# A change to a kernel

A Trainium2 kernel in raw Bass. Each change is traced through the code before it is run; then its result is given, and at the end why.

## The inputs

From the reference program:

~~~python
D_MODEL = 1024
BATCH = 1
SEQ = 1024
DEPTH = 1
HEAD_DIM = 64
N_Q_HEADS = 8
N_KV_HEADS = 2
GQ = N_Q_HEADS // N_KV_HEADS
WINDOW = 128
BLOCK = 128
ROPE_THETA = 10000.0
D_A = N_Q_HEADS * HEAD_DIM
D_KV = N_KV_HEADS * HEAD_DIM
CHUNK = 128
N_GROUPS = 4
D_B = D_MODEL // 2
GROUP_W = D_B // N_GROUPS
EPS = 1e-6
NEG = -1e30
SPLIT_SIZES = [D_A, D_KV, D_KV, D_A,
               D_B, D_B, D_B,
               2 * D_MODEL]
SPLIT_IDX = [int(s) for s in np.cumsum(SPLIT_SIZES)[:-1]]
D_IN = int(sum(SPLIT_SIZES))
DEPTH_2 = 2
PLE_DIM = 256
N_MIXERS = 2
GLA_HEADS = 4
GLA_KEY_DIM = D_MODEL // 2
GLA_VAL_DIM = D_MODEL
GLA_DK = GLA_KEY_DIM // GLA_HEADS
GLA_DV = GLA_VAL_DIM // GLA_HEADS
GLA_GATE_RANK = 16
GLA_GATE_NORMALIZER = 16.0
GLA_CHUNK = 64
GLA_IN = 2 * GLA_KEY_DIM + 2 * GLA_VAL_DIM + GLA_GATE_RANK
FOX_HEADS = 16
FOX_WIDTH = D_MODEL
FOX_HD = FOX_WIDTH // FOX_HEADS
FOX_BLOCK = 128
FOX_IN = 4 * FOX_WIDTH + FOX_HEADS
N_GLA = (DEPTH_2 + 1) // 2
def setup_inputs(seed=0):
    out = dict(first_inputs(seed))
    for name, value in second_inputs(seed + 1).items():
        if name != "x":
            out[name + "_2"] = value
    return out
def setup_inputs(seed=0):
    import zlib
    import numpy as np
    out = dict(_drawn_inputs(seed))
    spreads = {}
    factors = {'g_post': 2.891,
     'sinks': 8.0,
     'ln_v_g': 7.106,
     'ln_v_b': 8.0,
     'norm_mixer_2': 2.978,
     'gla_b_a_2': 2.836,
     'gla_o_norm_2': 6.101,
     'fox_q_norm_2': 8.0,
     'fox_k_norm_2': 8.0,
     'ple_norm_2': 8.0,
     'final_norm_2': 2.728}
    for name, (base, spread) in spreads.items():
        noise = np.random.default_rng([zlib.crc32(name.encode()), seed]).standard_normal(out[name].shape)
        drawn = base * np.exp(spread * noise) if base else spread * noise
        out[name] = __import__('jax').numpy.asarray(drawn.astype(out[name].dtype))
    for name, factor in factors.items():
        out[name] = (out[name] * factor).astype(out[name].dtype)
    return out
~~~

## The kernel

This version passes the check below. Parts that the changes do not touch are left out, as marked.

~~~python
from contextlib import ExitStack
import numpy as np
import concourse.bass as bass
from concourse import mybir
F32 = mybir.dt.float32
F32R = mybir.dt.float32r
I32 = mybir.dt.int32
ALU = mybir.AluOpType
ACT = mybir.ActivationFunctionType
AX = mybir.AxisListType
P = 128
D = 1024
S = 1024
KC = D // P
NB = S // P
HALF = 512
# ... lines 17 to 20 left out
GLA_HEADS, GLA_RANK = 4, 16
# ... lines 22 to 24 left out
T_PJ, T_WO, T_LR, T_GLA, T_GO, T_PLE0 = 38, 46, 54, 55, 79, 87
T_F, T_FOX, T_FO, T_PLE1, N_TILES = 95, 96, 128, 136, 144
RAW_SLOTS, W_SLOTS = 2, 4
U_Q, U_K, U_V, U_G, U_VB, U_ZA, U_U, U_ZB = 0, 4, 5, 6, 22, 26, 30, 34
# ... lines 29 to 36 stand in the diff
COL = {}
_at = 0
for _name, _n in _COLS:
    COL[_name] = (_at, _n)
    _at += _n
N_COLS = _at
ROW = {"sinks": (0, 8), "ln_g": (8, 512), "ln_b": (520, 512), "b_s": (1032, 512), "b_a": (1544, 512)}
# ... lines 44 to 47 left out
def build(nc, xT, pT, pos, cols, rows, mats, w_ada, w_tiles, ws_t, w_a2, ple_w, outT):
    ctx = ExitStack()
    base = (nc.sbuf_base + 31) // 32 * 32
    KB = 1024
    def sb(name, shape, at, dt=F32):
        return nc.alloc_sbuf_tensor_at(name, shape, dt, offset=base + int(at * KB))
    def sem(name):
        return ctx.enter_context(nc.semaphore(name))
    AH = sb("AH", [P, KC, S], 0, F32R)
    AL = sb("AL", [P, KC, S], 32, F32R)
    Y = sb("Y", [P, KC, S], 64)
    RAW = sb("RAW", [P, RAW_SLOTS, D], 96)
    WH = sb("WH", [P, W_SLOTS, D], 104, F32R)
    WL = sb("WL", [P, W_SLOTS, D], 120, F32R)
    CC = 136
# ... lines 63 to 71 left out
    GG = sb("GG", [P, KC], CC + 0.625)
    CACT = sb("CACT", [P, KC], CC + 0.65625)
    assert CC + 0.6875 <= 144 and N_COLS * 4 <= 480
    X = sb("X", [P, KC, S], 144)
    SQ = sb("SQ", [P, 2, S], 176)
    SQL = sb("SQL", [P, 2, S], 196)
    TN = sb("TN", [P, 2, S], 184)
    RS = sb("RS", [P, S], 192)
    SPARE = sb("SPARE", [P, 1], 206.25)
    RC = sb("RC", [P, NB], 206.5)
# ... lines 82 to 98 left out
    VSH = sb("VSH", [P, 2, 2, P], 184, F32R)
    VSL = sb("VSL", [P, 2, 2, P], 186, F32R)
    PR = sb("PR", [P, 2, 4, 2 * P], 188)
    PTH = sb("PTH", [P, 2, 4 * P], 196, F32R)
    PTL = sb("PTL", [P, 2, 4 * P], 200, F32R)
    SIG = sb("SIG", [P, 2, S], 80)
    NMAX = sb("NMAX", [P, 2, 4], 204)
    NM = sb("NM", [P, 2, 4], 204.0625)
    DEN = sb("DEN", [P, 2, 4], 204.125)
# ... lines 108 to 114 left out
    VNH = sb("VNH", [P, 2, HALF], 164, F32R)
    VNL = sb("VNL", [P, 2, HALF], 168, F32R)
    WSF = sb("WSF", [P, GROUPS, P], 172)
    WSH = sb("WSH", [P, GROUPS, P], 176, F32R)
    WSL = sb("WSL", [P, GROUPS, P], 178, F32R)
# ... lines 120 to 132 left out
    psG = ctx.enter_context(nc.psum_tensor("psG", [P, 4, HALF], F32))
    psA = ctx.enter_context(nc.psum_tensor("psA", [P, 4, HALF], F32))
    def unit(b):
        return psG[:, 2 * b:2 * b + 2, :].rearrange("p a f -> p (a f)")
    def pair(b):
        return psA[:, 2 * b:2 * b + 2, :].rearrange("p a f -> p (a f)")
    def mat(name):
        return MATS[:, MAT[name], :]
    def col(name, j=0):
        return COLS[:, COL[name][0] + j:COL[name][0] + j + 1]
    consts_loaded = sem("consts_loaded")
    x_part = [sem(f"x_part{i}") for i in range(4)]
    x_loaded = sem("x_loaded")
# ... lines 146 to 149 left out
    w_split = sem("w_split")
    tile_begun = sem("tile_begun")
    psum_full = sem("psum_full")
    a_free = sem("a_free")
    psum_free = sem("psum_free")
    a_high = sem("a_high")
    a_ready = sem("a_ready")
    sq_ready = sem("sq_ready")
# ... lines 158 to 164 stand in the diff
    tn_ready = sem("tn_ready")
    dve_step = sem("dve_step")
    act_step = sem("act_step")
    r_ready = sem("r_ready")
    class Chain:
        def __init__(self, eng, s):
            self.eng, self.sem, self.base, self.it, self.per, self.loc = eng, s, 0, 0, 0, 0
        def link(self, ins):
            ins.then_inc(self.sem, 1)
            self.loc += 1
            self.eng.wait_ge(self.sem, self.it * self.per + (self.base + self.loc))
        def loop(self, it, per):
            self.base, self.loc, self.it, self.per = self.base + self.loc, 0, it, per
        def done(self, n):
# ... lines 179 to 216 left out
    x_upd = sem("x_upd")
# ... lines 218 to 238 left out
        def cut(t, turn, i, first=False):
# ... lines 240 to 251 left out
    def three(out, wh, wl, xh, xl, start, stop):
        first = nc.tensor.matmul(out, wh, xh, start=start, stop=False)
        nc.tensor.matmul(out, wh, xl, start=False, stop=False)
        return first, nc.tensor.matmul(out, wl, xh, start=False, stop=stop)
# ... lines 256 to 262 left out
    def gemm(pe, t, u, slot, b, halves=(0, 1), kw=range(KC), ka=range(KC), begun=1, fill=None, free=True, release=False):
        if 0 in halves:
            pe.wait_ge(w_split, t + 1)
            if free:
                pe.wait_ge(psum_free, u - 1)
        mark = Begin(begun)
        def part(h, w, a, first, last):
            ws = slice(w * P, (w + 1) * P)
            xs = slice(h * HALF, (h + 1) * HALF)
            f, l = three(psG[:, 2 * b + h, :], WH[:, slot, ws], WL[:, slot, ws], AH[:, a, xs], AL[:, a, xs], first, last)
            mark.mark(f)
            return l
        kk = list(zip(kw, ka))
        if fill is None and not release:
            for h in halves:
                for n, (w, a) in enumerate(kk):
                    l = part(h, w, a, n == 0, n == len(kk) - 1)
        else:
            for n, (w, a) in enumerate(kk):
                if fill is not None:
                    pe.wait_ge(a_ready, KC * fill + a + 1)
                for h in halves:
                    l = part(h, w, a, n == 0, n == len(kk) - 1)
                if release and n < KC - 1:
                    l.then_inc(a_free, 1)
        if 1 in halves:
            l.then_inc(psum_full, 1)
    def gemm_slices(pe, t, u, slot, b, fill=None, begins=0, free=True):
        mark = Begin(1)
        order = [(h, c) for h in range(2) for c in range(KC)] if fill is None else [(h, c) for c in range(KC) for h in range(2)]
        def cut(h, c):
# ... lines 294 to 299 left out
            ws, xs = slice(c * P, (c + 1) * P), slice(h * HALF, (h + 1) * HALF)
# ... lines 301 to 303 left out
            if (h, c) == order[-1]:
                l.then_inc(psum_full, 1)
        for h, c in order:
            yield lambda h=h, c=c: cut(h, c)
    LAG = 4
    def side_by_side(first, second, fill, free=True):
        one = list(gemm_slices(nc.tensor, *first, fill, 0, free))
        two = list(gemm_slices(nc.tensor, *second, fill, 2 * (KC - LAG), free))
        for n in range(KC + LAG):
            behind = n - LAG
# ... lines 314 to 330 stand in the diff
    def pe_recip(pe, k):
        pe.wait_ge(rc_ready, k + 1)
        for n in range(NB):
            l = nc.tensor.transpose(psA[:, n // 4, (n % 4) * P:(n % 4 + 1) * P], RC[:, n:n + 1].to_broadcast([P, P]), mat("ident"))
        l.then_inc(rs_full, 1)
# ... lines 336 to 338 left out
    def pe_ada_direct(pe, i):
        if i == 0:
            pe.wait_ge(rc_ready, 1)
# ... lines 342 to 351 left out
            l = nc.tensor.matmul(ada_out(i)[0][:, n:n + 1], ASUM[i][:, n * P:(n + 1) * P], mat("ones")[:, 0:1], start=True, stop=True)
# ... lines 353 to 369 left out
            l = nc.tensor.transpose(psA[:, n // 4, (n % 4) * P:(n % 4 + 1) * P], M2[:, n * P:(n + 1) * P], mat("ident"))
        l.then_inc(v_turned, 1)
    def pe_swa(pe):
        def body(it, first, last=False):
            for i in range(4):
# ... lines 375 to 398 left out
                        l = nc.tensor.transpose(psA[:, 2 + hf, j * P:(j + 1) * P], PR[:, i % 2, j, hf * P:(hf + 1) * P], mat("ident"))
# ... lines 400 to 402 left out
                else:
                    pe_tokens(pe, T_VB, U_VB, [2, 3], 1, (0,))
                pe.wait_ge(pt_ready, u + 1)
                for hf in range(2):
                    _, l = three(psA[:, 2, :], VSH[:, i // 2, hf, :], VSL[:, i // 2, hf, :], PTH[:, hf, :], PTL[:, hf, :], hf == 0, hf == 1)
                l.then_inc(o_full, 1)
        gemm(pe, T_G, U_G, T_G % 4, 0, halves=(0,))
        body(0, True)
# ... lines 411 to 427 stand in the diff
                    for c in range(KC):
                        blk, ws = slice(n * P, (n + 1) * P), slice(c * P, (c + 1) * P)
                        wh, wl = WH[:, side, ws], WL[:, side, ws]
                        f, l = three(psG[:, 2 * b + h, s * width:(s + 1) * width], AH[:, c, blk], AL[:, c, blk], wh, wl, c == 0, c == KC - 1)
                        mark.mark(f)
            l.then_inc(psum_full, 1)
    def pe_sgu(pe):
        pe_tokens(pe, T_VB, U_VB, [2, 3], 0, (1,))
# ... lines 436 to 440 left out
    def pe_spatial(pe, j):
        if j == 0:
            pe.wait_ge(ws_ready, 1)
        for n in (2 * j, 2 * j + 1):
# ... lines 445 to 447 left out
            for g in range(GROUPS):
                gs = slice(g * P, (g + 1) * P)
                _, l = three(psA[:, n % 2, gs], VNH[:, n % 2, gs], VNL[:, n % 2, gs], WSH[:, g, :], WSL[:, g, :], True, True)
# ... lines 451 to 460 left out
        def tile(j, i, fill=None):
# ... lines 462 to 466 left out
    def pe_out(pe, t0, u0, fill, begun=0, release=False):
        for j in range(begun, KC):
            gemm(pe, t0 + j, u0 + j, (t0 + j) % 4, (u0 + j) % 2, fill=fill if j == 0 else None, release=release and j == KC - 1)
    def act_table(f):
        nc.scalar.activation(SPARE[:, :], mat("ones")[:, 0:1], f)
    def act_fill(act, f, src, ready, j, shift=None):
        act.wait_ge(ready[0], ready[1])
        if shift is None:
            nc.scalar.activation(AH[:, j, :], src, ACT.Copy).then_inc(a_high, 1)
        else:
# ... lines 477 to 499 stand in the diff
    def act_block1_in(act):
        act.wait_ge(consts_loaded, 48)
        nc.scalar.activation(CACT[:, :], COLS[:, COL["c"][0]:COL["c"][0] + KC], ACT.Silu).then_inc(cact_ready, 1)
        nc.scalar.activation(IDR[:, :], mat("ident"), ACT.Copy).then_inc(r_ready, 1)
        nc.scalar.activation(HIDE[:, :, :], MATS[:, MAT["hide_all"]:MAT["hide_all"] + 3, :], ACT.Copy).then_inc(r_ready, 1)
        for j in range(KC):
            act_squares(act, 0, j, X[:, j, :], (x_part[j // 2], 16))
        act_root(act, 0)
        act.wait_ge(rope_angle, 1)
        nc.scalar.activation(ABSR[:, :], RED[:, :], ACT.Abs).then_inc(act_step, 1)
        act.wait_ge(act_step, 1)
        nc.scalar.activation(COS[:, :], ABSR[:, :], ACT.Sin, bias=col("half_pi"), scale=-1.0).then_inc(rope_ready, 1)
# ... lines 512 to 521 left out
    def act_swa(act):
# ... lines 523 to 532 left out
        def body(it, first, last=False):
            for i in range(4):
# ... lines 535 to 542 left out
                for j in range(4):
                    nc.scalar.activation(PR[:, i % 2, j, :], psA[:, j // 2, (j % 2) * 256:(j % 2 + 1) * 256], ACT.Exp,
                                         bias=NM[:, i % 2, j:j + 1], accum_out=DEN[:, i % 2, j:j + 1])
# ... lines 546 to 572 left out
    def act_sgu(act):
# ... lines 574 to 576 left out
        for name, dst in (("ln_g", LNG[:, :]), ("ln_b", LNB[:, :]), ("b_s", BSB[:, :, :].rearrange("p g f -> p (g f)"))):
            at, n = ROW[name]
# ... lines 579 to 608 left out
    def act_merge(act):
# ... lines 610 to 617 left out
        act_fill(act, 1, Y[:, KC - 1, :], (y_gated, 12), KC - 1)
        with act.Fori(1, 4) as it:
            for b in range(2):
                act.wait_ge(m_ready, it * 2 + (b - 1))
                load(it * 2 + b, b)
        for j in range(KC):
# ... lines 624 to 639 stand in the diff
        dve.wait_ge(consts_loaded, 48)
        link(nc.vector.tensor_scalar(NSINK[:, :], SINK[:, :], -1.0, None, ALU.mult))
        dve.wait_ge(pos_loaded, 16)
        link(nc.vector.tensor_copy(ANG[:, :], POSI[:, :]))
        link(nc.vector.tensor_scalar(ANG[:, :], ANG[:, :], col("inv_freq"), None, ALU.mult))
        magic = 1.5 * 2.0 ** 23
        link(nc.vector.tensor_scalar(TURN[:, :], ANG[:, :], 1.0 / (2 * np.pi), magic, ALU.mult, ALU.add))
        link(nc.vector.tensor_scalar(TURN[:, :], TURN[:, :], -magic, None, ALU.add))
        hi = 6.28125
        mid = float(np.floor((2 * np.pi - hi) * 2 ** 21) / 2 ** 21)
        lo = float(2 * np.pi - hi - mid)
# ... lines 651 to 666 left out
    def dve_ada(dve, i, at):
        dve.wait_ge(ada_done, i + 1)
        b0 = COL["b_ada"][0] + at
# ... lines 670 to 675 left out
    def dve_low(f, j, src):
        nc.vector.wait_ge(a_high, KC * f + j + 1)
        nc.vector.tensor_tensor(AL[:, j, :], src, AH[:, j, :].bitcast(F32), ALU.subtract).then_inc(a_ready, 1)
    def dve_square(dve, k, j):
        dve.wait_ge(sq_ready, KC * k + j + 1)
        if j >= 2:
# ... lines 682 to 690 stand in the diff
        if k:
            dve_rs(dve, k)
        dve.wait_ge(rs_full, k + 1)
        def low(j):
            nc.vector.wait_ge(a_high, KC * f + j + 1)
            if shift is None:
                nc.vector.tensor_tensor(AL[:, j, :], TN[:, j % 2, :], AH[:, j, :].bitcast(F32), ALU.subtract).then_inc(a_ready, 1)
            else:
                nc.vector.scalar_tensor_tensor(AL[:, j, :], TN[:, j % 2, :], shift(j), AH[:, j, :].bitcast(F32),
                                               ALU.add, ALU.subtract).then_inc(a_ready, 1)
        for j in range(KC):
            if j >= 2:
                dve.wait_ge(a_ready, KC * f + j - 1)
            nc.vector.scalar_tensor_tensor(TN[:, j % 2, :], X[:, j, :], gain(j), pair(0), ALU.mult, ALU.mult).then_inc(tn_ready, 1)
            if j:
                dve.wait_ge(tn_ready, KC * n_fill + j)
                low(j - 1)
        dve.wait_ge(tn_ready, KC * n_fill + KC)
        low(KC - 1)
    def dve_rotate(dve, u, scale, dst):
# ... lines 711 to 713 left out
        for q in range(4):
            src, to = slice(32 * q, 32 * q + 32), slice(32 * (q ^ 1), 32 * (q ^ 1) + 32)
# ... lines 716 to 839 left out
    def dve_merge(dve):
        dve.wait_ge(y_gated, 12)
        dve_low(1, KC - 1, Y[:, KC - 1, :])
        def merge(it, b, ahead=0):
# ... lines 844 to 849 left out
            dve.wait_ge(psum_full, j * 2 + (U_PJ + 2))
            nc.vector.tensor_tensor(MB[:, b, :], unit(1), GB[:, b, :], ALU.mult).then_inc(psum_free, 1)
            dve.wait_ge(psum_free, j * 2 + (U_PJ + 2))
            nc.vector.tensor_tensor(Y[:, bass.ds(j, 1), :].rearrange("p a f -> p (a f)"), GA[:, b, :], MB[:, b, :],
                                    ALU.add).then_inc(m_ready, 1)
        with dve.Fori(0, 3) as it:
            for b in range(2):
                merge(it, b)
        merge(3, 0)
        merge(3, 1, KC // 2)
# ... lines 860 to 884 stand in the diff
    GRP = 2 * P
    QIH, QIL = sb("QIH", [P, S], 144, F32R), sb("QIL", [P, S], 148, F32R)
    KIH, KIL = sb("KIH", [P, S], 152, F32R), sb("KIL", [P, S], 156, F32R)
    GVH, GVL = sb("GVH", [P, NB, DV], 160, F32R), sb("GVL", [P, NB, DV], 168, F32R)
    KF = sb("KF", [P, S], 176)
    QF = sb("QF", [P, S], 180)
    DC = sb("DC", [P, S], 184)
    ATL = sb("ATL", [P, S], 184, F32R)
    KTH, KTL = sb("KTH", [P, NB, DK], 188, F32R), sb("KTL", [P, NB, DK], 192, F32R)
# ... lines 894 to 897 left out
    ALR = sb("ALR", [P, S], 207)
    STH, STL = sb("STH", [P, 2, DV], 211, F32R), sb("STL", [P, 2, DV], 213, F32R)
    LAH = sb("LAH", [P, NB, P], 215)
    EX = sb("EX", [P, S], 215)
# ... lines 902 to 906 left out
    PH, PL = sb("PH", [P, 2, S], 64, F32R), sb("PL", [P, 2, S], 72, F32R)
    PWH, PWL = sb("PWH", [P, 2, S], 80, F32R), sb("PWL", [P, 2, S], 88, F32R)
    RSB = sb("RSB", [P, S], 196)
    SG = sb("SG", [P, 2, S], 184)
    parked = sem("parked")
    x_early = sem("x_early")
    x_late = sem("x_late")
    wa_loaded = sem("wa_loaded")
# ... lines 915 to 946 left out
    achain.base = 1
    alink = achain.link
    def gla_units(h):
        first = U_GLA + GLA_UNITS * h
        names = ["k", "v0", "v1"] + (["next_la", "g0", "g1", "next_q"] if h < GLA_HEADS - 1 else ["g0", "g1"])
        u = {n: first + 2 + i for i, n in enumerate(names)}
        u["la"], u["q"] = (gla_units(h - 1)[n] for n in ("next_la", "next_q")) if h else (first, first + 1)
        return u
# ... lines 955 to 957 left out
    GLA_FILL_LAST = [4, 4, 0, 1, 4, 3, 4, 2]
    GLA_FILL_TURN_LAST = {3: 2, 5: 2, 7: 4}
    GLA_BEGUN = 2
# ... lines 961 to 978 stand in the diff
        pe.wait_ge(on_ready, h * 4 + (g + 1))
        for d in range(2):
            for b in range(2):
                at = d * GRP + b * P
                l = nc.tensor.transpose(psA[:, 2 + g % 2, at:at + P], OT[:, b, d * P:(d + 1) * P], mat("ident"))
        l.then_inc(ot_full, 1)
    def pe_gla_head(pe, h):
        u, t = gla_units(h), T_GLA + 6 * h
        more = h + 1 < GLA_HEADS
        pe.wait_ge(psum_free, u["la"] + 1)
        if h:
            pe.wait_ge(st_upd, h * N_ST)
# ... lines 991 to 1000 stand in the diff
        for n in range(NB):
            l = nc.tensor.transpose(psA[:, 2 + n // 4, (n % 4) * P:(n % 4 + 1) * P], KF[:, n * P:(n + 1) * P], mat("ident"))
        l.then_inc(kdt_full, 1)
        pe.wait_ge(qk_ready, h * 2 + 2)
        pe.wait_ge(dc_ready, h + 1)
        for n in range(NB):
            bs = slice(n * P, (n + 1) * P)
            _, l = three(psA[:, n // 4, (n % 4) * P:(n % 4 + 1) * P], KIH[:, bs], KIL[:, bs], QIH[:, bs], QIL[:, bs], True, True)
# ... lines 1009 to 1019 left out
        def fill(n):
            for _ in range(n):
                if queue:
                    queue.pop(0)()
        if not more:
            fill(GLA_AHEAD_LAST)
        def kv(n):
            if n >= 2:
                pe.wait_ge(st_upd, h * N_ST + (n - 1))
            _, l = three(psA[:, n % 2, 0:DV], KTH[:, n, :], KTL[:, n, :], GVH[:, n, :], GVL[:, n, :], True, True)
# ... lines 1030 to 1039 left out
        for n in range(NB):
# ... lines 1041 to 1054 left out
            if n:
                pe.wait_ge(st_ready, h * N_ST + n)
                bs = slice(n * P, (n + 1) * P)
                _, l = three(out(n), QIH[:, bs], QIL[:, bs], STH[:, (n - 1) % 2, :], STL[:, (n - 1) % 2, :], False, n % 2 == 1)
# ... lines 1059 to 1067 left out
    def act_gla_in(act):
        act.wait_ge(x_upd, KC)
        act.dma_start(park, X[:, :, :]).then_inc(parked, 16)
        act.wait_ge(r_ready, 2)
        act.wait_ge(ws_masked, 1)
        act.dma_start(WA2[0:GLA_RANK, :], w_a2).then_inc(wa_loaded, 16)
        at, n = ROW["b_a"]
        act.dma_start(WA2[GLA_RANK:GLA_RANK + 1, :], rows[:, at:at + n]).then_inc(wa_loaded, 16)
    def act_gla(act):
        act.wait_ge(lr_ones, 1)
        act.wait_ge(psum_full, U_LR + 1)
        nc.scalar.activation(ALR[0:GLA_RANK, :], unit(U_LR % 2)[0:GLA_RANK, :], ACT.Copy).then_inc(psum_free, 1)
        act_gla_logits(act, 0)
# ... lines 1081 to 1088 stand in the diff
        u = gla_units(h)
        more = h + 1 < GLA_HEADS
        def buf(x):
            return unit(u[x] % 2)
        act.wait_ge(dc_ready, h + 1)
        nc.scalar.activation(QF[:, :], DC[:, :], ACT.Exp)
        nc.scalar.activation(KF[:, :], DC[:, :], ACT.Exp, scale=-1.0)
        nc.scalar.activation(FE[:, :], FD[:, :], ACT.Exp).then_inc(e_ready, 1)
        act.wait_ge(psum_free, u["q"] + 1)
        nc.scalar.activation(QIH[:, :], QF[:, :], ACT.Copy).then_inc(qh_ready, 1)
        act.wait_ge(psum_free, u["k"] + 1)
        nc.scalar.activation(KIH[:, :], KF[:, :], ACT.Copy).then_inc(kh_ready, 1)
# ... lines 1101 to 1137 left out
    def dve_gla_in(dve):
        nc.vector.memset(ALR[0:GLA_RANK + 1, :], 1.0).then_inc(lr_ones, 1)
    def dve_gla(dve):
        dve.wait_ge(parked, 16)
        dve.wait_ge(a_ready, KC * 4)
        dve_gla_logits(dve, 0)
        for h in range(GLA_HEADS):
            dve_gla_head(dve, h)
    def dve_gla_logits(dve, h):
# ... lines 1147 to 1153 stand in the diff
            dve.wait_ge(psum_free, gla_units(h)["g1"] + 1)
        for d in range(2):
            y = Y[:, 2 * h + d, g * GRP:(g + 1) * GRP]
            l = nc.vector.scalar_tensor_tensor(y, psA[:, 2 + g % 2, d * GRP:(d + 1) * GRP], col("o_gain", d), y, ALU.mult, ALU.mult)
        l.then_inc(og_read, 1)
    def dve_gla_head(dve, h):
        u = gla_units(h)
        more = h + 1 < GLA_HEADS
        def buf(x):
            return unit(u[x] % 2)
        dve.wait_ge(cum_full, h + 1)
        cum = pair(0).rearrange("p (n t) -> p n t", t=P)
        link(nc.vector.tensor_scalar(MID[:, :], cum[:, :, HALF_BLOCK - 1], 1.0, None, ALU.mult))
        link(nc.vector.tensor_tensor(FD[:, :], cum[:, 0:N_ST, P - 1], MID[:, 0:N_ST], ALU.subtract))
        nc.vector.tensor_tensor(FD[:, :], FD[:, :], MID[:, 1:NB], ALU.add)
        nc.vector.tensor_tensor(DC[:, :].rearrange("p (n t) -> p n t", t=P), cum, MID[:, :].unsqueeze(2).to_broadcast([P, NB, P]),
                                ALU.subtract).then_inc(dc_ready, 1)
# ... lines 1171 to 1183 stand in the diff
            dve.wait_ge(vh_ready, h * 2 + (x + 1))
            nc.vector.tensor_tensor(GVL[:, 4 * x:4 * x + 4, :].rearrange("p n f -> p (n f)"), buf(f"v{x}"),
                                    GVH[:, 4 * x:4 * x + 4, :].rearrange("p n f -> p (n f)").bitcast(F32), ALU.subtract).then_inc(psum_free, 1)
        dve.wait_ge(kdth_ready, h + 1)
        nc.vector.tensor_tensor(KTL[:, :, :].rearrange("p n f -> p (n f)"), pair(1),
                                KTH[:, :, :].rearrange("p n f -> p (n f)").bitcast(F32), ALU.subtract).then_inc(kdt_ready, 1)
        dve.wait_ge(at_full, h + 1)
        link(nc.vector.tensor_scalar(ATF[:, :], pair(0), 3e38, -3e38, ALU.min, ALU.max))
        nc.vector.tensor_tensor(ATF[:, :].rearrange("p (n f) -> p n f", f=P), ATF[:, :].rearrange("p (n f) -> p n f", f=P),
                                mat("causal_sum").unsqueeze(1).to_broadcast([P, NB, P]), ALU.mult).then_inc(atf_ready, 1)
# ... lines 1194 to 1197 left out
        def update(n):
            dve.wait_ge(kv_full, h * N_ST + (n + 1))
            new = psA[:, n % 2, 0:DV]
            if n == 0:
                nc.vector.tensor_copy(STF[:, 0, :], new).then_inc(st_upd, 1)
                return
            dve.wait_ge(st_upd, h * N_ST + n)
            if n >= 2:
                dve.wait_ge(st_ready, h * N_ST + (n - 1))
            nc.vector.scalar_tensor_tensor(STF[:, n % 2, :], STF[:, (n - 1) % 2, :], FE[:, n - 1:n], new, ALU.mult, ALU.add).then_inc(st_upd, 1)
        def low(n):
            dve.wait_ge(st_high, h * N_ST + (n + 1))
            nc.vector.scalar_tensor_tensor(STL[:, n % 2, :], STF[:, n % 2, :], FE[:, n:n + 1], STH[:, n % 2, :].bitcast(F32),
                                           ALU.mult, ALU.subtract).then_inc(st_ready, 1)
# ... lines 1212 to 1235 left out
    X_LATE = [slice(7, 8), slice(1, 8, 2)]
# ... lines 1237 to 1240 left out
    def act_mixer_out(act, layer, f, u0, k, y_ready, early):
        for j in range(early, KC):
            act_fill(act, f, Y[:, j, :], y_ready(j), j)
            if j == KC - 1:
                late = X_LATE[layer]
                act.dma_start(X[:, late, :], park[:, late, :]).then_inc(x_late, 16)
        for j in range(KC):
# ... lines 1248 to 1251 left out
            if j in (0, 2):
# ... lines 1253 to 1256 left out
                dst = PWH if j else PH
# ... lines 1258 to 1276 left out
    def dve_mixer_out(dve, layer, f, u0, k, early):
        for j in range(early, KC):
            dve_low(f, j, Y[:, j, :])
        for j in range(KC):
# ... lines 1281 to 1291 left out
            if j in (0, 2):
                n = 2 * layer + j // 2
                high, low = (PWH, PWL) if j else (PH, PL)
# ... lines 1295 to 1300 left out
    def pe_ple(pe, layer, t0, u0, f, k):
        for j in range(KC):
# ... lines 1303 to 1314 left out
            for h in range(2):
                hs = slice(h * HALF, (h + 1) * HALF)
                for c in range(2):
                    _, l = three(psG[:, 2 * b + h, :], PWH[:, c, js], PWL[:, c, js], PH[:, c, hs], PL[:, c, hs], c == 0, c == 1)
# ... lines 1319 to 1339 left out
    def act_root_fill(act, k, n_fill, f, done):
        act_root(act, k)
        act.wait_ge(psum_full, done)
        act_norm_fill(act, k, n_fill, f)
# ... lines 1344 to 1421 left out
        lo = max(n * P, h * HALF)
# ... lines 1423 to 1457 left out
        for cut in v[:4]:
            cut()
        pe_fox_sums(pe, 0, 1)
        for cut in v[4:6]:
# ... lines 1462 to 1468 left out
        for cut in v[6:12]:
            cut()
        pe_fox_spread(pe, 0, 1)
        for cut in v[12:] + gate:
# ... lines 1473 to 1484 left out
        def fill(n, of=queue):
            for _ in range(n):
                if of:
                    of.pop(0)()
# ... lines 1489 to 1545 left out
            l = nc.tensor.transpose(psA[:, n // 4, (n % 4) * P:(n % 4 + 1) * P], VF[:, n * P:(n + 1) * P], mat("ident"))
# ... lines 1547 to 1749 left out
    def dve_fox_pair(dve, p, more):
# ... lines 1751 to 1762 left out
        def low(j):
            r, h, n, lo, w = piece(j)
            dve.wait_ge(ft_high, p * N_P + (j + 1))
            nc.vector.tensor_tensor(FTL[:, j % 2, 0:w], PF[:, j % 2, 0:w], FTH[:, j % 2, 0:w].bitcast(F32), ALU.subtract).then_inc(ft_ready, 1)
# ... lines 1767 to 1838 left out
    def _(sp):
# ... lines 1840 to 1843 left out
    def _(pool):
        pool_stream(pool)
    @block.tensor
    def _(pe):
        pe_block1_in(pe)
        pe_swa(pe)
# ... lines 1850 to 1860 stand in the diff
        pe_sum(pe, 4)
        pe_recip(pe, 4)
        pe_fox(pe)
        pe_out(pe, T_FO, U_FO, 7, FOX_BEGUN, True)
        pe_ple(pe, 1, T_PLE1, U_PLE1, 8, 5)
        pe_sum(pe, 6)
        pe_recip(pe, 6)
    @block.scalar
    def _(act):
        act_block1_in(act)
        act_swa(act)
        act_sgu(act)
# ... lines 1873 to 1882 stand in the diff
        act_fox_in(act)
        act_root_fill(act, 4, 2, 6, U_F)
        act_fox(act)
        act_mixer_out(act, 1, 7, U_FO, 5, lambda j: (fo_read, 4 * (j + 1)), N_FOX_CUT)
        act_ple(act, 1, U_PLE1, 6, 2)
        act_root(act, 6)
    @block.vector
    def _(dve):
        dve_block1_in(dve)
        dve_swa(dve)
        dve_sgu(dve)
# ... lines 1894 to 1901 stand in the diff
        dve_norm_fill(dve, 4, 2, 6, lambda j: col("norm1", j))
        dve_fox(dve)
        dve_mixer_out(dve, 1, 7, U_FO, 5, N_FOX_CUT)
        dve_ple(dve, 1, U_PLE1, 6, 2)
# ... lines 1906 to 1909 left out
def _weight_tiles(x):
# ... lines 1911 to 1913 left out
    at = np.cumsum([0, a, kv, kv, a, HALF, HALF, HALF, 2 * D])
# ... lines 1915 to 1923 left out
    tiles = chunks(paired(q)) + [k, v] + chunks(g) + vb
# ... lines 1925 to 2001 left out
~~~

## The check

Each version is built for the chip and then run in the instruction-level simulator with its race detector on. The run must end, and the outputs must be finite and agree with the reference within bounds. A version can fail by a data race, a semaphore race, a deadlock, NaN or inf, wrong values, a read of memory that it has not written, or a refusal by the build. The simulator fills memory that was never written with NaN and refuses most reads of bytes that still belong to an earlier tile.

## Change 1, to the kernel above

~~~diff
--- before.py
+++ after.py
@@ -29,8 +29,7 @@
 U_PJ, U_WO, U_LR, U_GLA, U_GO, U_PLE0 = 38, 54, 62, 63, 91, 99
 U_F, U_FOX, U_FO, U_PLE1, N_UNITS = 115, 116, 148, 156, 172
 GLA_UNITS = 7
-PE_NORM = 2
-PE_CHUNKS = 4
+SPLIT_NORM = 2
 _COLS = [("g_pre", 8), ("g_post", 8), ("b_ada", 24), ("c", 8), ("norm0", 8), ("norm1", 8), ("ple0", 8),
          ("ple1", 8), ("final", 8), ("o_gain", 2), ("q_gain", 1), ("k_gain", 1), ("b_f", 1),
          ("inv_freq", 1), ("rope_sign", 1), ("eps", 1), ("eps64", 1), ("half_pi", 1)]
@@ -158,7 +157,18 @@
     sq_used = sem("sq_used")
     sum_full = sem("sum_full")
     rms_ready = sem("rms_ready")
-    sq_late = sem("sq_late")
+    wo_full = sem("wo_full")
+    wo_free = sem("wo_free")
+    lo_squares = sem("lo_squares")
+    lo_added = sem("lo_added")
+    lo_sums = sem("lo_sums")
+    lo_root = sem("lo_root")
+    lo_rec = sem("lo_rec")
+    lo_spread = sem("lo_spread")
+    lo_upd = sem("lo_upd")
+    lo_tn = sem("lo_tn")
+    lo_high = sem("lo_high")
+    lo_ready = sem("lo_ready")
     sum_added = sem("sum_added")
     rc_ready = sem("rc_ready")
     rs_full = sem("rs_full")
@@ -314,17 +324,114 @@
             for cut in one[2 * n:2 * n + 2] + (two[2 * behind:2 * behind + 2] if behind >= 0 else []):
                 cut()
     def sq_base(k):
-        return (KC - 1) * k - (KC - 1 - PE_CHUNKS if k > PE_NORM else 0)
+        return (KC - 1) * k + (1 if k > SPLIT_NORM else 0)
     def pe_sums(src, at):
         for n in range(NB):
             l = nc.tensor.matmul(psA[:, 2, at + n:at + n + 1], src[:, n * P:(n + 1) * P], mat("ones")[:, 0:1], start=True, stop=True)
         return l
-    def pe_squares(pe):
-        for j in range(PE_CHUNKS):
-            pe.wait_ge(sq_ready, KC * PE_NORM + j + 1)
-            pe_sums(SQ[:, j % 2, :], NB * j).then_inc(sq_used, 1)
-        pe.wait_ge(sq_late, KC - 1 - PE_CHUNKS)
-        pe_sums(RS, NB * PE_CHUNKS).then_inc(sum_full, 1)
+    LO, HI = slice(0, HALF), slice(HALF, S)
+    WHOLE = KC // 2
+    def pe_half_sums(src, h, at):
+        for n in range(NB // 2):
+            s = (NB // 2 * h + n) * P
+            l = nc.tensor.matmul(psA[:, 2, at + n:at + n + 1], src[:, s:s + P], mat("ones")[:, 0:1], start=True, stop=True)
+            if n < NB // 2 - 1:
+                third = l
+        return third, l
+    def pe_half_spread(h):
+        for n in range(NB // 2):
+            m = NB // 2 * h + n
+            l = nc.tensor.transpose(psA[:, h, n * P:(n + 1) * P], RC[:, m:m + 1].to_broadcast([P, P]), mat("ident"))
+        return l
+    def half_cut(out, slot, c, cols):
+        ws = slice(c * P, (c + 1) * P)
+        return three(out, WH[:, slot, ws], WL[:, slot, ws], AH[:, c, cols], AL[:, c, cols], c == 0, c == KC - 1)
+    def pe_block1_out(pe):
+        for j in range(WHOLE):
+            gemm(pe, T_WO + j, U_WO + j, (T_WO + j) % 4, (U_WO + j) % 2, fill=2 if j == 0 else None)
+        for j in range(WHOLE, KC):
+            pe.wait_ge(w_split, T_WO + j + 1)
+            if j == WHOLE:
+                pe.wait_ge(psum_free, U_WO + WHOLE - 1)
+            elif j == WHOLE + 2:
+                pe.wait_ge(psum_free, U_WO + WHOLE)
+            for c in range(KC):
+                f, l = half_cut(psG[:, j - WHOLE, :], (T_WO + j) % 4, c, LO)
+                if j == WHOLE and c == 0:
+                    f.then_inc(tile_begun, 1)
+            l.then_inc(wo_full, 1)
+        for j in range(WHOLE, KC):
+            pe.wait_ge(wo_free, j - WHOLE + 1)
+            for c in range(KC):
+                f, l = half_cut(psG[:, j - WHOLE, :], (T_WO + j) % 4, c, HI)
+                if j > WHOLE and c == 0:
+                    f.then_inc(tile_begun, 1)
+                if (j, c) == (WHOLE, 2):
+                    pe.wait_ge(lo_added, KC - WHOLE)
+                    pe_half_sums(RS, 0, 0)[1].then_inc(lo_sums, 1)
+                elif (j, c) == (WHOLE, 5):
+                    pe.wait_ge(lo_rec, 1)
+                    pe_half_spread(0).then_inc(lo_spread, 1)
+            l.then_inc(psum_full, 1)
+        pe.wait_ge(lo_added, KC - WHOLE + KC - 1)
+        pe_half_sums(RS, 0, 4)[1].then_inc(lo_sums, 1)
+        pe.wait_ge(lo_rec, 2)
+        pe_half_spread(0).then_inc(lo_spread, 1)
+    def pe_gla_begin(pe):
+        lag, q = 2, T_GLA % 4
+        for n in range(KC + lag):
+            if n < KC:
+                if n == 0:
+                    pe.wait_ge(w_split, T_LR + 1)
+                    pe.wait_ge(psum_free, U_WO + 5)
+                pe.wait_ge(lo_ready, n + 1)
+                f, l = half_cut(psG[:, 0, :], T_LR % 4, n, LO)
+                if n == 0:
+                    f.then_inc(tile_begun, 1)
+            if n >= lag:
+                if n == lag:
+                    pe.wait_ge(w_split, T_GLA + 1)
+                    pe.wait_ge(psum_free, U_WO + 7)
+                half_cut(psG[:, 2, :], q, n - lag, LO)
+            if n == 0:
+                pe.wait_ge(sq_used, sq_base(2))
+                pe_half_sums(RS, 1, 8)[1].then_inc(sum_full, 1)
+            elif n == 3:
+                pe.wait_ge(rc_ready, 2)
+                pe_half_spread(1).then_inc(rs_full, 1)
+        pe.wait_ge(w_split, T_GLA + 2)
+        for c in range(KC):
+            half_cut(psA[:, 3, :], (T_GLA + 1) % 4, c, LO)
+        for j in range(KC):
+            pe.wait_ge(sq_ready, KC * SPLIT_NORM + j + 1)
+            third, l = pe_half_sums(SQ[:, j % 2, :], 1, 16 + 4 * j)
+            if j < KC - 1:
+                l.then_inc(sq_used, 1)
+            else:
+                third.then_inc(sq_used, 1)
+                l.then_inc(sum_full, 1)
+        pe.wait_ge(rc_ready, 3)
+        pe_half_spread(1).then_inc(rs_full, 1)
+        for n in range(KC + lag):
+            if n < KC:
+                pe.wait_ge(a_ready, KC * 3 + n + 1)
+                _, l = half_cut(psG[:, 1, :], T_LR % 4, n, HI)
+                if n == KC - 1:
+                    l.then_inc(psum_full, 1)
+            if n >= lag:
+                f, l = half_cut(psG[:, 3, :], q, n - lag, HI)
+                if n == KC:
+                    f.then_inc(tile_begun, 1)
+                if n == KC + lag - 1:
+                    l.then_inc(psum_full, 1)
+        pe.wait_ge(wa_loaded, 32)
+        pe.wait_ge(psum_free, U_LR + 1)
+        pe_gla_logits(pe, 0)
+        for c in range(KC):
+            f, l = half_cut(psA[:, 2, :], (T_GLA + 1) % 4, c, HI)
+            if c == 0:
+                f.then_inc(tile_begun, 1)
+        l.then_inc(psum_full, 1)
     def pe_sum(pe, k):
         pe.wait_ge(sq_used, sq_base(k + 1))
         pe_sums(RS, 0).then_inc(sum_full, 1)
@@ -411,17 +518,16 @@
         with pe.Fori(1, 3) as it:
             body(it, False)
         body(3, False, True)
-    def pe_tokens(pe, t, u, tiles, begun, units, b0=None):
+    def pe_tokens(pe, t, u, tiles, begun, units, free=None):
         width = len(tiles) * P
         lo, hi = min(tiles), max(tiles) + 1
         side = slice(lo, hi, (hi - lo - 1) // (len(tiles) - 1))
-        b0 = u % 2 if b0 is None else b0
         per = HALF // width
         mark = Begin(begun)
         pe.wait_ge(w_split, t + len(tiles))
         for v in units:
-            b = (b0 + v) % 2
-            pe.wait_ge(psum_free, u + (v - 1))
+            b = (u + v) % 2
+            pe.wait_ge(psum_free, free[v] if free else u + (v - 1))
             for h in range(2):
                 for s in range(per):
                     n = (2 * v + h) * per + s
@@ -477,23 +583,17 @@
             nc.scalar.activation(AH[:, j, :], src, ACT.Identity, bias=shift).then_inc(a_high, 1)
     def act_squares(act, k, j, src, ready):
         act.wait_ge(ready[0], ready[1])
-        own = j == (PE_CHUNKS if k == PE_NORM else 0)
-        late = j - PE_CHUNKS - 1 if k == PE_NORM else -1
-        if own and k:
+        if j == 0 and k:
             act.wait_ge(sum_full, k)
-        elif late >= 2:
-            act.wait_ge(sq_late, late - 1)
-        elif late < 0 and not own and (j >= 3 or k):
-            act.wait_ge(sq_used, sq_base(k) + max(j - (1 if k == PE_NORM else 2), 0))
-        dst = RS[:, :] if own else SQL[:, late % 2, :] if late >= 0 else SQ[:, j % 2, :]
+        elif j and (j >= 3 or k):
+            act.wait_ge(sq_used, sq_base(k) + max(j - 2, 0))
+        dst = SQ[:, j % 2, :] if j else RS[:, :]
         nc.scalar.activation(dst, src, ACT.Square).then_inc(sq_ready, 1)
     def act_root(act, k):
-        if k == PE_NORM:
-            act.wait_ge(sum_added, 1)
-        else:
-            act.wait_ge(sum_full, k + 1)
-        sums = RC[:, :] if k == PE_NORM else psA[:, 2, 0:NB]
-        nc.scalar.activation(RC[:, :], sums, ACT.Sqrt, bias=col("eps"), scale=1.0 / D).then_inc(rms_ready, 1)
+        act.wait_ge(sum_full, k + 1)
+        nc.scalar.activation(RC[:, :], psA[:, 2, 0:NB], ACT.Sqrt, bias=col("eps"), scale=1.0 / D).then_inc(rms_ready, 1)
+    def act_half_root(h, src):
+        return nc.scalar.activation(RC[:, 4 * h:4 * h + 4], src, ACT.Sqrt, bias=col("eps"), scale=1.0 / D)
     def act_norm_fill(act, k, n_fill, f, shift=None):
         for j in range(KC):
             act_fill(act, f, TN[:, j % 2, :], (tn_ready, KC * n_fill + j + 1), j, None if shift is None else shift(j))
@@ -624,16 +724,65 @@
             if j in (0, KC // 2):
                 act.wait_ge(psum_full, U_WO - 1 + j // 4)
             act_fill(act, 2, Y[:, j, :], (m_ready, j + 1), j)
-    def act_project(act, u0, k, f):
-        for j in range(KC):
-            act_squares(act, k, j, unit((u0 + j) % 2), (psum_full, u0 + j + 1))
-            act.wait_ge(a_ready, KC * (f + 1))
-            nc.scalar.activation(Y[:, j, :], unit((u0 + j) % 2), ACT.Copy).then_inc(psum_free, 1)
-        act_root(act, k)
     def act_block1_out(act):
         act.wait_ge(m_ready, KC)
         act.dma_start(X[:, :, :], xT.rearrange("c p s -> p c s")).then_inc(x_loaded, 16)
-        act_project(act, U_WO, 1, 2)
+        for j in range(WHOLE):
+            act_squares(act, 1, j, unit((U_WO + j) % 2), (psum_full, U_WO + j + 1))
+            act.wait_ge(a_ready, KC * 3)
+            nc.scalar.activation(Y[:, j, :], unit((U_WO + j) % 2), ACT.Copy).then_inc(psum_free, 1)
+        for j in range(WHOLE, KC):
+            act.wait_ge(wo_full, j - WHOLE + 1)
+            if j < WHOLE + 2:
+                act.wait_ge(sq_used, sq_base(1) + j - 2)
+            else:
+                act.wait_ge(lo_added, j - WHOLE - 1)
+            nc.scalar.activation(SQ[:, j % 2, LO], psG[:, j - WHOLE, :], ACT.Square).then_inc(lo_squares, 1)
+            nc.scalar.activation(Y[:, j, LO], psG[:, j - WHOLE, :], ACT.Copy).then_inc(wo_free, 1)
+        act.wait_ge(lo_sums, 1)
+        act_half_root(0, psA[:, 2, 0:4]).then_inc(lo_root, 1)
+        def updated(j):
+            act.wait_ge(lo_upd, j + 1)
+            if j >= 3:
+                act.wait_ge(lo_added, KC - WHOLE + j - 2)
+            dst = SQL[:, j % 2, LO] if j else RS[:, LO]
+            nc.scalar.activation(dst, X[:, j, LO], ACT.Square).then_inc(lo_squares, 1)
+        def square_hi(j):
+            act.wait_ge(psum_full, U_WO + j + 1)
+            if j >= WHOLE + 2:
+                act.wait_ge(sq_used, sq_base(1) + j - 2)
+            nc.scalar.activation(SQ[:, j % 2, HI], psG[:, j - WHOLE, :], ACT.Square).then_inc(sq_ready, 1)
+        def copy_hi(j):
+            nc.scalar.activation(Y[:, j, HI], psG[:, j - WHOLE, :], ACT.Copy).then_inc(psum_free, 1)
+        behind = {0: 4, 2: 5, 5: 6}
+        for j in range(KC):
+            updated(j)
+            if j in behind:
+                square_hi(behind[j])
+                copy_hi(behind[j])
+        square_hi(KC - 1)
+        act.wait_ge(lo_sums, 2)
+        act_half_root(0, psA[:, 2, 4:8]).then_inc(lo_root, 1)
+        copy_hi(KC - 1)
+        def fill_lo(j):
+            act.wait_ge(lo_tn, j + 1)
+            nc.scalar.activation(AH[:, j, LO], TN[:, j % 2, LO], ACT.Copy).then_inc(lo_high, 1)
+        fill_lo(0)
+        fill_lo(1)
+        act.wait_ge(sum_full, 2)
+        act_half_root(1, psA[:, 2, 8:12]).then_inc(rms_ready, 1)
+        for j in range(2, KC):
+            fill_lo(j)
+        for j in range(KC):
+            act.wait_ge(x_upd, j + 1)
+            act.wait_ge(sq_used, sq_base(2) + j - 1)
+            nc.scalar.activation(SQ[:, j % 2, HI], X[:, j, HI], ACT.Square).then_inc(sq_ready, 1)
+        act_gla_in(act)
+        act.wait_ge(sum_added, 1)
+        act_half_root(1, RC[:, 4:8]).then_inc(rms_ready, 1)
+        for j in range(KC):
+            act.wait_ge(tn_ready, KC + j + 1)
+            nc.scalar.activation(AH[:, j, HI], TN[:, j % 2, HI], ACT.Copy).then_inc(a_high, 1)
     chain = Chain(nc.vector, dve_step)
     link = chain.link
     def dve_rope_tables(dve):
@@ -682,9 +831,6 @@
             dve.wait_ge(sq_used, sq_base(k) + j - 1)
         nc.vector.tensor_tensor(RS[:, :], RS[:, :], SQ[:, j % 2, :], ALU.add).then_inc(sq_used, 1)
     def dve_rs(dve, k):
-        if k == PE_NORM:
-            dve.wait_ge(sum_full, k + 1)
-            nc.vector.tensor_reduce(RC[:, :], psA[:, 2, 0:(PE_CHUNKS + 1) * NB].rearrange("p (j n) -> p n j", n=NB), AX.X, ALU.add).then_inc(sum_added, 1)
         dve.wait_ge(rms_ready, k + 1)
         nc.vector.reciprocal(RC[:, :], RC[:, :]).then_inc(rc_ready, 1)
     def dve_norm_fill(dve, k, n_fill, f, gain, shift=None):
@@ -860,25 +1006,75 @@
         for j in range(KC // 2, KC):
             dve_low(2, j, Y[:, j, :])
     def dve_block1_out(dve):
-        def late(j):
-            n = j - PE_CHUNKS - 1
-            dve.wait_ge(sq_ready, KC * PE_NORM + j + 1)
-            if n:
-                dve.wait_ge(sq_late, n)
-            nc.vector.tensor_tensor(RS[:, :], RS[:, :], SQL[:, n % 2, :], ALU.add).then_inc(sq_late, 1)
-        for j in range(1, KC):
+        lo, hi = psA[:, 0, :], psA[:, 1, :]
+        def add_lo(j):
+            dve.wait_ge(lo_squares, j - WHOLE + 1)
+            if j == WHOLE:
+                dve.wait_ge(sq_used, sq_base(1) + WHOLE - 1)
+            else:
+                dve.wait_ge(lo_added, j - WHOLE)
+            nc.vector.tensor_tensor(RS[:, LO], RS[:, LO], SQ[:, j % 2, LO], ALU.add).then_inc(lo_added, 1)
+        def add_hi(j):
+            dve.wait_ge(sq_ready, KC + j + 1)
+            dve.wait_ge(sq_used, sq_base(1) + j - 1)
+            nc.vector.tensor_tensor(RS[:, HI], RS[:, HI], SQ[:, j % 2, HI], ALU.add).then_inc(sq_used, 1)
+        def add_updated(j):
+            dve.wait_ge(lo_squares, KC - WHOLE + j + 1)
+            if j > 1:
+                dve.wait_ge(lo_added, KC - WHOLE + j - 1)
+            nc.vector.tensor_tensor(RS[:, LO], RS[:, LO], SQL[:, j % 2, LO], ALU.add).then_inc(lo_added, 1)
+        def update(j, cols, spread, done):
+            if j >= 2:
+                dve.wait_ge(done, j - 1)
+            link(nc.vector.scalar_tensor_tensor(TN[:, j % 2, cols], Y[:, j, cols], GG[:, j:j + 1], spread, ALU.mult, ALU.mult))
+            nc.vector.tensor_tensor(X[:, j, cols], X[:, j, cols], TN[:, j % 2, cols], ALU.add).then_inc(done, 1)
+        def fill(j, cols, spread, base, tn, high, ready):
+            def low(j):
+                dve.wait_ge(high, base[1] + j + 1)
+                nc.vector.tensor_tensor(AL[:, j, cols], TN[:, j % 2, cols], AH[:, j, cols].bitcast(F32), ALU.subtract).then_inc(ready, 1)
+            if j < KC:
+                if j >= 2:
+                    dve.wait_ge(ready, base[1] + j - 1)
+                nc.vector.scalar_tensor_tensor(TN[:, j % 2, cols], X[:, j, cols], col("norm0", j), spread, ALU.mult, ALU.mult).then_inc(tn, 1)
+            if j:
+                dve.wait_ge(tn, base[0] + j)
+                low(j - 1)
+        for j in range(1, WHOLE):
             dve_square(dve, 1, j)
-        dve_rs(dve, 1)
+        for j in range(WHOLE, KC):
+            add_lo(j)
+        dve.wait_ge(lo_root, 1)
+        nc.vector.reciprocal(RC[:, 0:4], RC[:, 0:4]).then_inc(lo_rec, 1)
+        dve.wait_ge(lo_spread, 1)
+        dve.wait_ge(x_loaded, 16)
+        behind = {1: 4, 4: 5, 6: 6}
+        for j in range(KC):
+            update(j, LO, lo, lo_upd)
+            if j >= 2:
+                add_updated(j - 1)
+            if j in behind:
+                add_hi(behind[j])
+        add_updated(KC - 1)
+        add_hi(KC - 1)
+        dve.wait_ge(lo_root, 2)
+        nc.vector.reciprocal(RC[:, 0:4], RC[:, 0:4]).then_inc(lo_rec, 1)
+        dve.wait_ge(lo_spread, 2)
+        for j in range(KC + 1):
+            fill(j, LO, lo, (0, 0), lo_tn, lo_high, lo_ready)
+            if j == 2:
+                dve.wait_ge(rms_ready, 2)
+                nc.vector.reciprocal(RC[:, 4:8], RC[:, 4:8]).then_inc(rc_ready, 1)
         dve.wait_ge(rs_full, 2)
-        dve.wait_ge(x_loaded, 16)
         for j in range(KC):
-            if j >= 2:
-                dve.wait_ge(x_upd, j - 1)
-            link(nc.vector.scalar_tensor_tensor(TN[:, j % 2, :], Y[:, j, :], GG[:, j:j + 1], pair(0), ALU.mult, ALU.mult))
-            nc.vector.tensor_tensor(X[:, j, :], X[:, j, :], TN[:, j % 2, :], ALU.add).then_inc(x_upd, 1)
-            if j > PE_CHUNKS + 1:
-                late(j - 1)
-        late(KC - 1)
+            update(j, HI, hi, x_upd)
+        dve_gla_in(dve)
+        dve.wait_ge(sum_full, 3)
+        nc.vector.tensor_reduce(RC[:, 4:8], psA[:, 2, 16:16 + 4 * KC].rearrange("p (j n) -> p n j", n=4), AX.X, ALU.add).then_inc(sum_added, 1)
+        dve.wait_ge(rms_ready, 3)
+        nc.vector.reciprocal(RC[:, 4:8], RC[:, 4:8]).then_inc(rc_ready, 1)
+        dve.wait_ge(rs_full, 3)
+        for j in range(KC + 1):
+            fill(j, HI, hi, (KC, KC * 3), tn_ready, a_high, a_ready)
     DK, DV = P, 2 * P
     HALF_BLOCK = P // 2
     N_ST = NB - 1
@@ -961,18 +1157,16 @@
     GLA_CUT = {2: (0, 1), 3: (2, 3), 4: (4,), 5: (5,)}
     N_GLA_CUT = 6
     def pe_gla(pe):
-        gemm(pe, T_LR, U_LR, T_LR % 4, U_LR % 2, fill=3)
-        pe.wait_ge(wa_loaded, 32)
-        pe.wait_ge(psum_free, U_LR + 1)
-        pe_gla_logits(pe, 0)
-        gemm(pe, T_GLA, gla_units(0)["q"], T_GLA % 4, gla_units(0)["q"] % 2)
+        pe_gla_begin(pe)
         for h in range(GLA_HEADS):
             pe_gla_head(pe, h)
+    def gla_buf(h, x):
+        return unit((gla_units(h)[x] + (h == 0 and x in ("la", "q"))) % 2)
     def pe_gla_logits(pe, h):
         u = gla_units(h)["la"]
         pe.wait_ge(psum_free, u - 1)
         for n in range(NB):
-            l = nc.tensor.matmul(psG[:, 2 * (u % 2) + n // 4, (n % 4) * P:(n % 4 + 1) * P], ALR[0:GLA_RANK + 1, n * P:(n + 1) * P],
+            l = nc.tensor.matmul(gla_buf(h, "la")[:, n * P:(n + 1) * P], ALR[0:GLA_RANK + 1, n * P:(n + 1) * P],
                                  WA2[:, h * P:(h + 1) * P], start=True, stop=True)
         l.then_inc(psum_full, 1)
     def pe_gla_turn(pe, h, g):
@@ -991,10 +1185,10 @@
         for n in range(NB):
             l = nc.tensor.matmul(psA[:, n // 4, (n % 4) * P:(n % 4 + 1) * P], LAH[:, n, :], mat("decay_sum"), start=True, stop=True)
         l.then_inc(cum_full, 1)
-        gemm(pe, t + 1, u["k"], (t + 1) % 4, u["k"] % 2)
         if h:
+            gemm(pe, t + 1, u["k"], (t + 1) % 4, u["k"] % 2)
             pe_gla_turn(pe, h - 1, 3)
-        pe_tokens(pe, t + 2, u["v0"], [(t + 2) % 4, (t + 3) % 4], 1, (0, 1))
+        pe_tokens(pe, t + 2, u["v0"], [(t + 2) % 4, (t + 3) % 4], 1, (0, 1), None if h else (u["q"], u["q"] + 1))
         pe.wait_ge(psum_free, u["k"] + 1)
         if h:
             pe.wait_ge(og_read, h * 4)
@@ -1081,8 +1275,8 @@
         for h in range(GLA_HEADS):
             act_gla_head(act, h)
     def act_gla_logits(act, h):
-        act.wait_ge(psum_full, gla_units(h)["la"] + 1)
-        alink(nc.scalar.activation(EX[:, :], unit(gla_units(h)["la"] % 2), ACT.Abs))
+        act.wait_ge(psum_full, gla_units(h)["la" if h else "q"] + 1)
+        alink(nc.scalar.activation(EX[:, :], gla_buf(h, "la"), ACT.Abs))
         alink(nc.scalar.activation(EX[:, :], EX[:, :], ACT.Exp, scale=-1.0))
         nc.scalar.activation(EX[:, :], EX[:, :], ACT.Ln, bias=mat("ones")[:, 0:1]).then_inc(la_log, 1)
     def act_gla_head(act, h):
@@ -1147,7 +1341,7 @@
         u = gla_units(h)["la"]
         dve.wait_ge(la_log, h + 1)
         dve.wait_ge(psum_free, u)
-        nc.vector.scalar_tensor_tensor(LAH[:, :, :].rearrange("p n f -> p (n f)"), unit(u % 2), 0.0, EX[:, :], ALU.min, ALU.subtract).then_inc(psum_free, 1)
+        nc.vector.scalar_tensor_tensor(LAH[:, :, :].rearrange("p n f -> p (n f)"), gla_buf(h, "la"), 0.0, EX[:, :], ALU.min, ALU.subtract).then_inc(psum_free, 1)
     def dve_gla_out(dve, h, g):
         dve.wait_ge(ot_full, h * 4 + (g + 1))
         if g == 0:
@@ -1171,13 +1365,16 @@
         dve.wait_ge(e_ready, h + 1)
         dve.wait_ge(psum_full, u["q"] + 1)
         dve.wait_ge(psum_free, u["q"])
-        nc.vector.scalar_tensor_tensor(QF[:, :], buf("q"), DK ** -0.5, QF[:, :], ALU.mult, ALU.mult).then_inc(psum_free, 1)
+        nc.vector.scalar_tensor_tensor(QF[:, :], gla_buf(h, "q"), DK ** -0.5, QF[:, :], ALU.mult, ALU.mult).then_inc(psum_free, 1)
         dve.wait_ge(qh_ready, h + 1)
         nc.vector.tensor_tensor(QIL[:, :], QF[:, :], QIH[:, :].bitcast(F32), ALU.subtract).then_inc(qk_ready, 1)
         dve.wait_ge(psum_full, u["k"] + 1)
-        nc.vector.tensor_tensor(KF[:, :], buf("k"), KF[:, :], ALU.mult).then_inc(psum_free, 1)
         if h:
+            nc.vector.tensor_tensor(KF[:, :], buf("k"), KF[:, :], ALU.mult).then_inc(psum_free, 1)
             dve_gla_out(dve, h - 1, 3)
+        else:
+            nc.vector.tensor_tensor(KF[:, LO], psA[:, 3, :], KF[:, LO], ALU.mult)
+            nc.vector.tensor_tensor(KF[:, HI], psA[:, 2, :], KF[:, HI], ALU.mult).then_inc(psum_free, 1)
         dve.wait_ge(kh_ready, h + 1)
         nc.vector.tensor_tensor(KIL[:, :], KF[:, :], KIH[:, :].bitcast(F32), ALU.subtract).then_inc(qk_ready, 1)
         for x in range(2):
@@ -1850,11 +2047,7 @@
         pe_sgu(pe)
         pe_gating(pe)
         pe_merge(pe)
-        pe_out(pe, T_WO, U_WO, 2)
-        pe_sum(pe, 1)
-        pe_recip(pe, 1)
-        pe_squares(pe)
-        pe_recip(pe, 2)
+        pe_block1_out(pe)
         pe_gla(pe)
         pe_out(pe, T_GO, U_GO, 4, GLA_BEGUN, True)
         pe_ple(pe, 0, T_PLE0, U_PLE0, 5, 3)
@@ -1873,10 +2066,6 @@
         act_gating(act)
         act_merge(act)
         act_block1_out(act)
-        for j in range(KC):
-            act_squares(act, 2, j, X[:, j, :], (x_upd, j + 1))
-        act_gla_in(act)
-        act_root_fill(act, 2, 1, 3, U_LR)
         act_gla(act)
         act_mixer_out(act, 0, 4, U_GO, 3, lambda j: (og_read, 4 * (j // 2) + 4), N_GLA_CUT)
         act_ple(act, 0, U_PLE0, 4, 1)
@@ -1894,8 +2083,6 @@
         dve_gating(dve)
         dve_merge(dve)
         dve_block1_out(dve)
-        dve_gla_in(dve)
-        dve_norm_fill(dve, 2, 1, 3, lambda j: col("norm0", j))
         dve_gla(dve)
         dve_mixer_out(dve, 0, 4, U_GO, 3, N_GLA_CUT)
         dve_ple(dve, 0, U_PLE0, 4, 1)
~~~

### Trace

1. Hunks, in order.
 - Constants: `SPLIT_NORM = 2` replaces `PE_NORM` and `PE_CHUNKS`.
 - Semaphores: `sq_late` goes; `wo_*` and `lo_*` arrive.
 - PE: `sq_base` changes; `pe_block1_out` and `pe_gla_begin` work on column halves (psG banks 0-3, psA banks 0-3).
 - `pe_tokens`: `b0` becomes `free`.
 - ACT: `act_squares` and `act_root` are simplified; `act_block1_out` is split (SQ, SQL, RS, RC, Y, AH).
 - DVE: `dve_rs` is shortened; `dve_block1_out` is split (TN, X, AL, RC).
 - GLA: `gla_buf` swaps la and q for head 0, and head 0's k sits in psA banks 3 and 2.
 - The engine bodies drop the moved calls.

2. PE output tiles. U_WO = 54. Whole tiles j=0..3 take `psum_free` to 58. The j=4 LO matmuls write psG bank 0 after `psum_free` >= 57, when j=2 has left unit 0. Bank 1 (j=5) is the same unit. j=6 writes bank 2 after 58, when j=3 has left unit 1. Each HI group waits `wo_free, j - WHOLE + 1`, carried by the LO Copy. The Square reading the same bank precedes that Copy on ACT, whose queue the Trainium skill calls strict FIFO. The banks are safe.

3. Weight slots. Tiles 50..53 use slots 2,3,0,1, all live through both halves. Begun marks come at LO of 50, then at HI of 51, 52, 53, each after the preceding tile's last HI matmul. Tile 53 needs slot 1 from tile 49, finished before the mark of 50. LR 54 uses slot 2, q 55 slot 3, k 56 slot 0. The mark for q comes at `n == KC`, after LR's HI cut at n=7, so it does not release slot 2 early. The mark for k follows q's last cut. The total is three, as for the three former gemms. The stream code is left out, but these marks keep their meaning: earlier tiles are finished.

4. Norm 1 LO. ACT square j=4 waits `sq_used` 9 (SQ slot 0 read at j=2), j=5 waits 10, j=6 waits `lo_added` 1, j=7 waits 2. DVE's four adds give `lo_added` 4. PE at (4,2) waits 4 and sums RS LO; ACT roots, DVE inverts, and PE at (4,5) waits `lo_rec` 1. Could PE block its own producers? All four `wo_full` increments were issued before HI began, and these ACT and DVE steps need no HI result. No cycle.

5. The interleaved update. ACT order: u0, sq4, c4, u1, u2, sq5, c5, u3, u4, u5, sq6, c6, u6, u7, sq7. DVE order: up0, up1, hi4, up2, au1, up3, au2, up4, au3, hi5, up5, au4, up6, au5, hi6, up7, au6, au7, hi7.
 - hi4 needs `sq_ready` 13 = 8+4+1, from sq4 after u0.
 - u3 needs `lo_added` 5, from au1, whose `lo_squares` 6 comes from u1.
 - u5 needs au3 (7) and up5, which follows hi5; sq5 follows u2.
 - sq6 needs `sq_used` 11, from hi4; sq7 needs 12, from hi5.
 - u7 needs up7 and au5 (9); up7 follows hi6, whose sq6 precedes u6.
 
 It drains. au7 leaves `lo_added` 11, exactly PE's `KC - WHOLE + KC - 1`; hi7 leaves `sq_used` 14 = `sq_base(2)`.

6. Buffer reuse there. u0 overwrites RS LO only after `lo_sums` 1, so PE has read it; add_hi touches RS HI. SQL slot 1 is rewritten at u3 after au1. The TN temporary is ordered by `link` and `done`. The second root overwrites RC[0:4] after `lo_sums` 2, which PE issues after its first spread, and the second spread overwrites psA bank 0 after `lo_rec` 2, behind every LO update.

7. LO fill and the second half of norm 1. ACT writes AH LO only after `lo_sums` 2, behind every WO matmul. After fill_lo(1), ACT waits `sum_full` 2; PE issues that at n=0, needing `lo_ready` 1 from DVE's trip j=1. DVE waits `rms_ready` 2 after trip j=2, which needs only `lo_high` 2. PE waits `rc_ready` 2 at n=3 after needing `lo_ready` 4? DVE reaches low(3) only after its reciprocal, and that depends on PE's n=0 alone. No cycle. LR in bank 0 waits `psum_free` 59 (j=4 copied); q in bank 2 waits 61 (j=6). Banks 1 and 3 are written later, behind `rc_ready` 2, which follows `copy_hi(7)`.

8. Norm 2 HI. ACT squares wait 13, 14, 15...; PE raises `sq_used` to 15 at j=0. Only the last tile uses `third`: does `sq_used` 22 expose SQ slot 1 while the fourth matmul reads it? `third` is n=2, so yes in isolation. The next writer of slot 1's bytes is ACT's Exp into QF in head 0, after ACT's wait for `sum_added` 1, which DVE raises behind `sum_full` 3, carried by that fourth matmul. Closed. Totals: 22 = `sq_base(3)`, and `sq_ready` 24. Columns 16..47 of psA bank 2 hold the sums; DVE reduces them after `sum_full` 3, while PE waits for `rc_ready` 3.

9. HI fill. Bases are 8 for `tn_ready` and 24 for `a_high` and `a_ready`, giving 16 and 32. PE waits 25..32. X HI reaches the fill through `x_upd`, the ACT squares and `sum_full` 3. The park DMA waits `x_upd` 8, and ACT has already passed `lo_upd` 8; the concurrent fill only reads X. `dve_gla` still waits `parked` 16. ALR (207 KB) lies clear of RC (206.5 KB, 32 bytes).

10. Head 0 numbering. la=63, q=64, k=65, v0=66, v1=67. `psum_full` now runs LR 63, q 64, la 65, k 66. ACT's logits wait `q`+1 = 65, matching the swap. la goes to unit (63+1)%2 = 0 after LR was copied (`psum_free` 63); q is in unit 1. DVE frees la at 64, q at 65 (requiring `psum_full` 65, later than q's result), k at 66. v0 writes unit 0 after 64 and v1 writes unit 1 after 65, matching the new tuple.

11. k in psA. LO is accumulated in bank 3 and HI in bank 2, the latter after the reduction (`rc_ready` 3). The cumulative sums use banks 0 and 1, whose fill readers finished. DVE multiplies both halves of KF, each with a single PSUM input; the second carries `psum_free` 66, and strict FIFO covers the first. PE turns KF into banks 2 and 3 only after `psum_free, u["k"] + 1` = 66, and ACT's KIH waits the same.

12. Group starts and legality. LR and q alternate in different banks, so neither start clears the other's bits. The single-column sums in bank 2 start alone, with no open group there. All matmul outputs stay within one 2 KiB bank. GpSimd gains no access, and no new allocation appears. Unseen lines may use removed names; nothing printed does.

13. No fault follows from the printed lines. The riskiest access is the early `third.then_inc(sq_used, 1)` beside the last SQ read; `act.wait_ge(sum_added, 1)`, which DVE raises behind `sum_full` 3, closes it. The two-engine interleaving of step 5 is next, and its counts drain. A pass is forecast, with residual risk in the omitted stream and GLA lines.

Verdict before the run: it passes the check (chance of passing: 86 in 100).

### Result

The version passed the check. It also gave the right result on a Trainium2 chip.

## Why change 1 passed

A near version deadlocked:

~~~text
DeadlockException: Deadlock detected!
simulate(): machine quiescent with 28 timeline(s) still parked — deadlock:
  core 0 I-11652: parked on SemWait { wait: SyncWait { sync_type: semaphore, id: 134, ant_name: Some("lo_high"), wait_mode: sem_ge_imm, wait_value: Some(2), wait_reg: None }, receive_overhead_ns: 7 }
  core 0 I-13099: parked on SemWait { wait: SyncWait { sync_type: semaphore, id: 113, ant_name: Some("w_split"), wait_mode: sem_ge_reg, wait_value: None, wait_reg: Some("SP_tmp_207") }, receive_overhead_ns: 0 }
[cut]
~~~

From that version to this one:

~~~diff
--- before.py
+++ after.py
@@ -394,8 +394,8 @@
                     pe.wait_ge(psum_free, U_WO + 7)
                 half_cut(psG[:, 2, :], q, n - lag, LO)
-            if n == 2:
+            if n == 0:
                 pe.wait_ge(sq_used, sq_base(2))
                 pe_half_sums(RS, 1, 8)[1].then_inc(sum_full, 1)
-            elif n == 5:
+            elif n == 3:
                 pe.wait_ge(rc_ready, 2)
                 pe_half_spread(1).then_inc(rs_full, 1)
@@ -769,7 +769,8 @@
             nc.scalar.activation(AH[:, j, LO], TN[:, j % 2, LO], ACT.Copy).then_inc(lo_high, 1)
         fill_lo(0)
+        fill_lo(1)
         act.wait_ge(sum_full, 2)
         act_half_root(1, psA[:, 2, 8:12]).then_inc(rms_ready, 1)
-        for j in range(1, KC):
+        for j in range(2, KC):
             fill_lo(j)
         for j in range(KC):
~~~

The easiest place to break is the overlap of the LO fill with the HI half of norm 1. The code decides it through a cycle of semaphore waits.

In the near version ACT ran `fill_lo(0)` and then `act.wait_ge(sum_full, 2)`, leaving `lo_high` at 1. PE raised `sum_full` only at `n == 2`, behind `pe.wait_ge(lo_ready, n + 1)`, but DVE had raised `lo_ready` only to 1, so PE would stop at n=1. DVE, in trip j=2, waited in `low(1)` for `lo_high` 2. The message names that last wait, in I-11652. The PE and ACT links are read from the code. The parked `w_split` wait in I-13099 is likely a consequence.

The passing version issues the sums at `if n == 0:`, needing only `lo_ready` 1, which comes from `fill_lo(0)` and trip j=1. ACT then gets `sum_full` 2. This move is the essential one. Adding `fill_lo(1)` alone would leave PE at n=2 waiting for `lo_ready` 3, while DVE after trip j=2 waits for `rms_ready` 2 (not run). By the same counts `n == 0` without the added `fill_lo(1)` would also drain (not run). The spread may sit at `n == 3` or `n == 5`, since the reciprocal depends on neither.

The trace in hindsight. Step 7 decided it: it noted `sum_full` 2 issued "at n=0, needing `lo_ready` 1 from DVE's trip j=1", and that DVE's trip j=2 needs only `lo_high` 2. These are the counts that the near version violated.



Step 13 ranked the early `third.then_inc(sq_used, 1)` as riskiest and left out step 7's cycle, the one that the near run shows breaking. Step 3 rested on left-out stream code for the meaning of the `tile_begun` marks, and step 12 on unseen uses of removed names. The simulator pass settles both doubts for the simulator, and the reported chip run gave the right result.

To carry over. When reductions are slotted into a PE loop that waits per chunk on ACT and DVE, count how many chunks those engines can finish before they themselves wait for the reduction, and check that PE issues it no later than that.
